# A change to a kernel

A Trainium2 kernel in Tile. Each change is traced through the code before it is run; then its result is given, and at the end why.

## The inputs

From the reference program:

~~~python
D_MODEL = 1024
BATCH = 1
SEQ = 2048
DEPTH = 1
MIX_WIDTH = D_MODEL
HEAD_DIM = 64
ATTN_WIDTH = MIX_WIDTH // 2
ATTN_HEADS = ATTN_WIDTH // HEAD_DIM
SGU_WIDTH = MIX_WIDTH - ATTN_WIDTH
SGU_GROUP_DIM = 64
SGU_GROUPS = SGU_WIDTH // SGU_GROUP_DIM
SGU_CHUNK = 128
DILATED_PATTERNS = ((128, 1), (512, 4), (2048, 16))
BLOCK_Q = 128
ROPE_THETA = 500000.0
ROT_DIM = HEAD_DIM // 4
ROT_HALF = ROT_DIM // 2
D_FF = ((8 * D_MODEL // 3 + 255) // 256) * 256
IN_PROJ_WIDTH = 3 * ATTN_WIDTH + 2 * SGU_WIDTH
RMS_EPS = 1e-6
LN_EPS = 1e-5
kernel_name = "hymba_dilated_attn_gmlp_sandwich_block"
_drawn_inputs = setup_inputs
def setup_inputs(seed: int = 0) -> dict:
    key = jax.random.key(seed)
    ks = jax.random.split(key, 20)
    f32 = jnp.float32
    def nrm(k, shape, scale):
        return jax.random.normal(k, shape, f32) * scale
    def gain(k, width):
        return 1.0 + 0.05 * jax.random.normal(k, (DEPTH, width), f32)
    x = jax.random.normal(ks[0], (BATCH, SEQ, D_MODEL), f32)
    offsets = jax.random.randint(ks[1], (BATCH, 1), 0, 4096, dtype=jnp.int32)
    positions = (jnp.arange(SEQ, dtype=jnp.int32)[None, :] + offsets).astype(jnp.int32)
    return {
        "x": x,
        "positions": positions,
        "pre_mix_norm": gain(ks[2], D_MODEL),
        "w_in": nrm(ks[3], (DEPTH, D_MODEL, IN_PROJ_WIDTH), D_MODEL ** -0.5),
        "sgu_ln_gain": gain(ks[4], SGU_WIDTH),
        "sgu_ln_bias": nrm(ks[5], (DEPTH, SGU_WIDTH), 0.02),
        "sgu_w_spatial": nrm(ks[6], (DEPTH, SGU_GROUPS, SGU_CHUNK, SGU_CHUNK), 0.5 * SGU_CHUNK ** -0.5),
        "sgu_b_spatial": 1.0 + nrm(ks[7], (DEPTH, SGU_GROUPS, SGU_CHUNK), 0.1),
        "attn_out_norm": gain(ks[8], ATTN_WIDTH),
        "sgu_out_norm": gain(ks[9], SGU_WIDTH),
        "w_out": nrm(ks[10], (DEPTH, MIX_WIDTH, D_MODEL), MIX_WIDTH ** -0.5),
        "post_mix_norm": gain(ks[11], D_MODEL),
        "pre_ffn_norm": gain(ks[12], D_MODEL),
        "w_gate": nrm(ks[13], (DEPTH, D_MODEL, D_FF), D_MODEL ** -0.5),
        "w_up": nrm(ks[14], (DEPTH, D_MODEL, D_FF), D_MODEL ** -0.5),
        "w_down": nrm(ks[15], (DEPTH, D_FF, D_MODEL), D_FF ** -0.5),
        "post_ffn_norm": gain(ks[16], D_MODEL),
    }
def setup_inputs(seed=0):
    import zlib
    import numpy as np
    out = dict(_drawn_inputs(seed))
    spreads = {}
    factors = {'sgu_ln_gain': 6.077, 'sgu_ln_bias': 32.533}
    for name, (base, spread) in spreads.items():
        noise = np.random.default_rng([zlib.crc32(name.encode()), seed]).standard_normal(out[name].shape)
        drawn = base * np.exp(spread * noise) if base else spread * noise
        out[name] = __import__('jax').numpy.asarray(drawn.astype(out[name].dtype))
    for name, factor in factors.items():
        out[name] = (out[name] * factor).astype(out[name].dtype)
    return out
~~~

## The kernel

This version passes the check below. Parts that the changes do not touch are left out, as marked.

~~~python
from contextlib import ExitStack
from itertools import islice
import numpy as np
import concourse.bass as bass
import concourse.tile as tile
from concourse import mybir
from concourse.masks import make_identity
F32 = mybir.dt.float32
F32R = mybir.dt.float32r
I32 = mybir.dt.int32
AF = mybir.ActivationFunctionType
ALU = mybir.AluOpType
PSUM = bass.MemoryType.PSUM
DRAM = bass.MemoryType.DRAM
P = 128
SEQ = 2048
DM = 1024
NM = 4
TB = 512
NH = 8
HD = 64
DFF = 2816
NFF = DFF // P
NG = NFF // 2
PROD = (1, 2, 5, 6, 3, 7, 4)
KT = DM // P
# ... lines 27 to 32 left out
    for _ in range(n):
# ... lines 34 to 39 left out
def shape_constants():
# ... lines 41 to 53 left out
    freq = np.float32(500000.0) ** (-np.arange(0, 16, 2, dtype=np.float32) / np.float32(16))
    fcol = np.repeat(freq, 16)[:, None]
    t4 = np.concatenate([m2.T, m2.T, m1.T, m0.T], axis=1)
# ... lines 57 to 62 left out
W_RAW = 3
HP_W = 1000
HP_E = 1000
HP_Q = 200
HP_O = 100
HP_P = -20
# ... lines 69 to 75 stand in the diff
BIG = 3.0e38
# ... lines 77 to 83 stand in the diff
F_RAW = 4
F_SUM = 6
# ... lines 86 to 96 left out
class Body:
    def __init__(self, tc, ctx, t):
        self.tc, self.nc, self.ctx, self.t = tc, tc.nc, ctx, t
        self.const = ctx.enter_context(tc.tile_pool(name="const", bufs=1))
        self.dram = ctx.enter_context(tc.tile_pool(name="scr", bufs=1, space=DRAM))
# ... lines 102 to 104 left out
        self.psv = self.early.enter_context(tc.tile_pool(name="psv", bufs=2, space=PSUM))
        self.tiny = ctx.enter_context(tc.tile_pool(name="tiny", bufs=1))
        self.wp = ctx.enter_context(tc.tile_pool(name="wp", bufs=1))
        self.wr = self.early.enter_context(tc.tile_pool(name="wr", bufs=1))
        d = self.dram
        self.kT = [[d.tile([512, TB], F32, name=f"kT{m}_{s}") for s in range(2)] for m in range(NM)]
        self.qT = [[d.tile([512, TB], F32, name=f"qT{m}_{s}") for s in range(2)] for m in range(NM)]
        self.vD = [d.tile([NH, TB, P], F32, name=f"vD{m}") for m in range(NM)]
        self.wc = [[d.tile([P, 512], F32, name=f"wc{c}_{k}") for k in range(KT)] for c in range(5)]
# ... lines 114 to 118 left out
        self.fD = [d.tile([NFF, P, TB], F32, name=f"fD{m}") for m in range(2)]
        self.fS = [[d.tile([P, TB], F32, name=f"fS{i}_{g}") for g in range(NG)] for i in range(8)]
        self.tS = [[d.tile([P, TB], F32, name=f"tS{i}_{g}") for g in range(NG)] for i in range(8)]
        self.rR = [d.tile([TB], F32, name=f"rR{m}") for m in range(NM)]
        self.aT = [d.tile([4, P, TB], F32, name=f"aT{m}") for m in range(NM)]
        self.sT = [d.tile([4, P, TB], F32, name=f"sT{m}") for m in range(NM)]
        self.x1 = [d.tile([TB, DM], F32, name=f"x1_{m}") for m in range(NM)]
        self.hD = d.tile([KT, 2, P, TB], F32, name="hD")
        self.rA = [d.tile([2 * TB], F32, name=f"rA{x}") for x in range(2)]
    def dma(self, out, in_):
        if out.dtype == F32R:
            out = out.bitcast(F32)
# ... lines 131 to 136 stand in the diff
        y = self.tiny.tile([parts, n], F32, name=name + "_y", tag="rs_y", bufs=5, padded_shape=[P, 32])
        w = self.tiny.tile([parts, n], F32, name=name + "_w", tag="rs_w", bufs=2, padded_shape=[P, 32])
# ... lines 139 to 141 left out
        for _ in range(3):
# ... lines 143 to 146 left out
    def wtile(self, src, perm=False, shape=None, save=None, pool=None, bufs=None):
        nc = self.nc
        pool, bufs = (pool, bufs) if pool else (self.wp, W_SPL)
        raw = self.wr.tile([P, 512], F32, name="w_raw", tag="w_raw", bufs=W_RAW)
        hi = pool.tile([P, 512], F32R, name="w_hi", tag="w_hi", bufs=bufs)
        lo = pool.tile([P, 512], F32R, name="w_lo", tag="w_lo", bufs=bufs)
        dst = raw if shape is None else raw.rearrange("p (a b) -> p a b", a=shape)
        self.dma(dst, src)
        if perm:
            rv = raw.rearrange("p (h a d) -> p a h d", h=8, a=8)
            hv = hi.rearrange("p (a h d) -> p a h d", h=8, a=8)
            lv = lo.rearrange("p (a h d) -> p a h d", h=8, a=8)
        else:
            rv, hv, lv = raw, hi, lo
        with self.tc.high_priority(HP_W):
# ... lines 162 to 168 stand in the diff
        hi = self.wp.tile([P, 512], F32R, name="w_hi", tag="w_hi", bufs=W_SPL)
        lo = self.wp.tile([P, 512], F32R, name="w_lo", tag="w_lo", bufs=W_SPL)
        self.dma(raw, src)
        self.dma(lo, saved)
        with self.tc.high_priority(HP_W):
            if perm:
                self.nc.scalar.copy(hi.rearrange("p (a h d) -> p a h d", h=8, a=8),
                                    raw.rearrange("p (h a d) -> p a h d", h=8, a=8))
            else:
                self.nc.scalar.copy(hi, raw)
        return hi, lo
    def group(self, nk, load, mms, evac, tail=2):
        nc = self.nc
        banks = [self.psd.tile([P, 512], F32, name="d", tag="d") for _ in range(4)]
# ... lines 183 to 192 left out
        ws = [load(k) for k in range(nk - tail, nk)]
        for b in range(4):
            for k in range(nk - tail, nk):
                emit(k, ws[k - nk + tail], b)
            with self.tc.high_priority(HP_E):
# ... lines 198 to 243 left out
        for src, dst in ((s, self.sinD), (c, self.cosD)):
            self.dma(dst.rearrange("i (g t) -> (i g) t", t=P), src)
    def spatial(self, pool):
# ... lines 247 to 253 left out
        for half in range(2):
# ... lines 255 to 258 left out
            lo = wsl[:, 4 * half:4 * half + 4, :].rearrange("p g i -> p (g i)")
            nc.scalar.copy(h, ps)
            nc.vector.tensor_tensor(lo, ps, h.bitcast(F32), ALU.subtract)
        self.wsD = self.dram.tile([P, 2, 8, P], F32, name="wsD")
        self.dma(self.wsD[:, 0], wsh)
        self.dma(self.wsD[:, 1], wsl)
    def prep(self, src, pool, tag, gcol, hi, lo, r=None, first=False):
# ... lines 266 to 288 left out
        for n in range(2):
# ... lines 290 to 293 left out
            for kt in range(4 * n, 4 * n + 4):
# ... lines 295 to 300 left out
                nc.vector.scalar_tensor_tensor(lo[kt], ps, g, hi[kt].bitcast(F32), ALU.mult, ALU.subtract)
                yield
    def stats(self, m, pool):
        nc = self.nc
        ss = self.tiny.tile([P, 2, 4], F32, name="ss", tag="ss", bufs=4)
        for n in range(2):
            for j in range(4):
                xr = pool.tile([P, 512], F32, name="xst", tag="xst", bufs=2)
                self.dma(xr, self.t["x"][0, m * TB + j * P:m * TB + (j + 1) * P, 512 * n:512 * n + 512])
                nc.scalar.activation(self.junk, xr, AF.Square, accum_out=ss[:, n, j:j + 1])
# ... lines 311 to 315 left out
    def ip_load(self, c):
        first, self.seen[c] = not self.seen[c], True
        w_in = self.t["w_in"][0].rearrange("(k p) c -> k p c", p=P)
        if not first:
            return lambda k: self.wcached(w_in[k, :, c * 512:(c + 1) * 512], self.wc[c][k], c < 2)
        return lambda k: self.wtile(w_in[k, :, c * 512:(c + 1) * 512], save=self.wc[c][k])
    def ip_load2(self, c, pool):
        self.seen[c] = True
        w_in = self.t["w_in"][0].rearrange("(k p) c -> k p c", p=P)
        kept = {}
        def load(k):
# ... lines 327 to 333 stand in the diff
        self.h[m] = [[pool.tile([P, TB], F32R, name=n, tag=n, bufs=KT) for _ in range(KT)] for n in ("hh", "hl")]
        return self.h[m]
    def ip_start(self, m, pool, first=False):
        hh, hl = self.ip_tiles(m, pool)
        yield from self.prep(self.t["x"][0, m * TB:(m + 1) * TB], self.ip, ("big", 4), 0, hh, hl, self.r0[m], first)
# ... lines 339 to 351 stand in the diff
        def mms(k, w, b):
            s = slice(b * P, (b + 1) * P)
# ... lines 354 to 361 left out
    def rotary(self, m, pool, tabs, n=1):
        rows = slice(m * TB, (m + 1) * TB)
        cs = pool.tile([P, TB], F32, name="cs", tag="cs", bufs=n)
        sn = pool.tile([P, TB], F32, name="sn", tag="sn", bufs=n)
        for half in range(2):
            for dst, src in ((cs, self.cosD), (sn, self.sinD)):
                self.dma(dst[64 * half:64 * half + 64], src[:, rows].unsqueeze(0).broadcast_to([8, 8, TB]))
        tabs[m] = cs, sn
    def ip_kq(self, m, sec, load, tabs):
        nc, pool, v = self.nc, self.ip, self.nc.vector
        scr = (self.qT, self.kT)[sec][m]
        def evac(b, ps):
            cs, sn = tabs[m]
            oh = pool.tile([P, TB], F32R, name="io", tag="io", bufs=4)
            ol = pool.tile([P, TB], F32R, name="io", tag="io", bufs=4)
            ohv, olv, src = self.s4(oh), self.s4(ol), self.i4(ps)
            if b == 0:
# ... lines 379 to 382 left out
                v.tensor_tensor(w, ps, cs, ALU.mult)
                v.tensor_tensor(w, w, u, ALU.add)
# ... lines 385 to 392 stand in the diff
        def evac(b, ps):
            pv = ps.rearrange("p (h e d) -> p h e d", h=4, e=2)
            for e in range(2):
# ... lines 396 to 402 stand in the diff
        tabs = {}
        self.rotary(m, self.ip, tabs)
# ... lines 405 to 407 left out
    def ip_su(self, m):
# ... lines 409 to 416 left out
        def evac_s(b, ps):
# ... lines 418 to 424 left out
            vh, vl = (pool.tile([P, 4, 512], F32R, name=n, tag="big", bufs=4) for n in ("vh", "vl"))
# ... lines 426 to 432 left out
        def evac_u(b, ps):
            if b == 0:
                part["ug"] = pool.tile([P, 4, 512], F32, name="ug", tag="big", bufs=4)
            nc.scalar.activation(part["ug"][:, b, :], ps, AF.Gelu)
        yield from self.group(KT, self.ip_load(3), self.tok(m), evac_u)
    def ip_gate(self, m):
# ... lines 439 to 446 stand in the diff
            ps = self.psq.tile([P, 512], F32, name="qk", tag="qk")
            for gg in range(2):
# ... lines 449 to 451 left out
                nc.tensor.matmul(o, ws[:, 0, g, :], vh[:, :, c], start=True, stop=False)
                nc.tensor.matmul(o, ws[:, 0, g, :], vl[:, :, c], start=False, stop=False)
                nc.tensor.matmul(o, ws[:, 1, g, :], vh[:, :, c], start=False, stop=True)
# ... lines 455 to 466 left out
        for _ in range(GATE_LAG):
            yield
        for ft in range(4):
            ps = self.psq.tile([P, 512], F32, name="qk", tag="qk")
            for j in range(4):
# ... lines 472 to 478 stand in the diff
        return ap.rearrange("p (r i) -> p i r", r=4)
    @staticmethod
# ... lines 481 to 486 left out
    def stacks(self, x, h):
        nc, pool = self.nc, self.ap
        nkm = 2 * (x + 1)
        def rows(scr):
            return scr.rearrange("(a h d) t -> h a d t", a=8, h=8)[h]
        qs = pool.tile([P, 4, 2, P], F32R, name="qs", tag="qs", bufs=1)
        ql = pool.tile([P, 4, 2, P], F32R, name="ql", tag="ql", bufs=1)
        ks = [pool.tile([P, TB], F32R, name="ks", tag="ks", bufs=4) for _ in range(nkm)]
        for mm in range(2):
            q = self.qT[2 * x + mm]
            for dst, src in ((qs[0:64], q[0]), (qs[64:128], q[0]), (ql[0:64], q[1]), (ql[64:128], q[1])):
                self.dma(dst[:, :, mm, :], rows(src))
        for m in range(nkm):
            for s in range(2):
                self.dma(ks[m][64 * s:64 * s + 64, :], rows(self.kT[m][s]))
        nf = 7 * x
        k1 = pool.tile([P, 8 + x, P], F32R, name="k1", tag="k1", bufs=1, padded_shape=[P, 9, P])
        for m in range(nf // 4, nkm):
            lo = max(nf, 4 * m)
            n = 4 * m + 4 - lo
            nc.gpsimd.tensor_copy(k1[:, lo - nf:lo - nf + n, :].rearrange("p j (r i) -> p j r i", r=4),
                                  ks[m].rearrange("p (r j i) -> p j r i", r=4, j=4)[:, 4 - n:4])
        return ks, k1, nf, qs, ql
    def values(self, x, h):
        pool = self.ap
        nkm = 2 * (x + 1)
        v4 = [pool.tile([P, 4, P], F32R, name="v4", tag="v4", bufs=4) for _ in range(nkm)]
        n0 = 0 if x == 0 else 7
        v1t = pool.tile([P, 8 * (x + 1) - n0, P], F32R, name="v1", tag="v1", bufs=1, padded_shape=[P, 9, P])
        v1 = {n: v1t[:, n - n0, :] for n in range(n0, 8 * (x + 1))}
        for m in range(nkm):
            self.dma(v4[m].rearrange("p r d -> p (r d)"), self.vD[m][h].rearrange("(i r) d -> i (r d)", r=4))
            lo = max(n0, 4 * m)
            cnt = 4 * m + 4 - lo
            if cnt > 0:
                src = self.vD[m][h].rearrange("(j i r) d -> r i j d", r=4, i=32)
                for r in range(4):
                    self.dma(v1t[32 * r:32 * r + 32, lo - n0:lo - n0 + cnt, :], src[r, :, 4 - cnt:4])
        return v4, v1
# ... lines 526 to 534 left out
            v.tensor_tensor(red[0:n], red[0:n], oth[0:n], op)
        return red
# ... lines 537 to 543 stand in the diff
            o = u[1][1] * 256 + u[1][2] * 128
            return a[:, o:o + u[2]]
# ... lines 546 to 567 left out
    def scores(self, x, h, st):
        nc, v, pool = self.nc, self.nc.vector, self.ap
        ks, k1, nf, qs, ql = self.stacks(x, h)
# ... lines 571 to 573 left out
        n0 = 8 * x
# ... lines 575 to 587 left out
        for n in range(max(0, n0 - 1), n0 + 8):
            kq = n - n0
            lo, hi = max(kq, 0), min(kq + 2, 8)
# ... lines 591 to 606 left out
        for us, cm in tiles:
# ... lines 608 to 610 left out
            with self.tc.high_priority(HP_Q):
                for u in us:
                    o = self.uview(u, ps, off)
                    if u[1][0] == "p":
                        n0 = u[1][1]
                        if wide(us, u):
                            o, n0 = ps[:, off:off + 256].rearrange("p (r c) -> p r c", r=4), n0 - 1
# ... lines 618 to 647 left out
    def mix(self, x, h, st, pair):
        nc, v, pool = self.nc, self.nc.vector, self.ap
        tiles, S, macc = st.pop(h)
        v4, v1 = self.values(x, h)
# ... lines 652 to 659 left out
        a1 = pool.tile([P, 1024], F32, name="a1", tag="a1", bufs=1)
        if h % 2 == 0:
            pair["at"] = pool.tile([P, 1024], F32, name="at", tag="at", bufs=1)
            pair["un"] = pool.tile([P, 1024], F32, name="un2", tag="un2", bufs=1)
            pair["rb"] = pool.tile([P, 1024], F32, name="rb", tag="rb", bufs=1)
        at, un2, rb = pair["at"], pair["un"], pair["rb"]
        seen = set()
        cnt = 0
        for phase in range(2):
            sel = [(us, s) for (us, cm), s in zip(tiles, S) if (cm is None) == (phase == 1)]
            banks = [self.psv.tile([P, 512], F32, name="pv", tag="pv") for _ in range(2)]
# ... lines 671 to 681 left out
            def pv(us, ph, pl, phase=phase, banks=banks, first=first, last=last):
                nonlocal cnt
                off = 0
                for u in us:
# ... lines 686 to 690 left out
                    else:
                        parts = []
                        for b in (0, 1):
                            lo, hi = max(u[1][1], 4 * b), min(u[1][2], 4 * b + 4)
# ... lines 695 to 707 left out
            for us, s in sel:
# ... lines 709 to 727 left out
                todo.append((us, ph, pl))
# ... lines 729 to 733 left out
            for b in range(2):
# ... lines 735 to 738 left out
                else:
# ... lines 740 to 742 left out
                    v.tensor_tensor(at[A, c].rearrange("p (i r) -> p r i", r=4),
# ... lines 744 to 748 left out
        dd = self.dram.tile([1024], F32, name=f"dd{x}_{h}")
        self.to_row(red[0:32], dd, "dn")
        self.dma(rb[A], dd.partition_broadcast(64))
        if h % 2 == 1:
            for mm in range(2):
                c = slice(512 * mm, 512 * mm + 512)
# ... lines 755 to 761 stand in the diff
                nc.scalar.activation(un2, at, AF.Square)
                v.tensor_tensor(self.ssq[x], self.ssq[x], un2, ALU.add)
        yield
    def attn_norm(self, x):
        red = self.lanes(self.ssq[x], ALU.add, "an")
# ... lines 767 to 774 stand in the diff
        nc, pool = self.nc, self.ap
# ... lines 776 to 783 stand in the diff
            for dst, src in ((qs[0:64], q[0]), (qs[64:128], q[0]), (ql[0:64], q[1]), (ql[64:128], q[1])):
                self.dma(dst[:, :, mm, :], rows(src))
# ... lines 786 to 801 stand in the diff
            cnt = 4 * m + 4 - lo
            if cnt > 0:
# ... lines 804 to 810 stand in the diff
            us = [("s", r, mm, 2 * x + mm + 1) for mm in range(2)]
            out += [us] if x == 0 else [[u] for u in us]
        for u in range(4):
            out.append([("p", 8 * x + n, max(8 * x + n - 1, 0)) for n in (2 * u, 2 * u + 1)])
        return out
    def tq_scores(self, x, ld, units, md, h2):
        nc, v, pool = self.nc, self.nc.vector, self.ap
        qs, ql, q1, ks = ld[:4]
        M, D = md
        ps = self.psq.tile([P, 512], F32, name="qk", tag="qk")
        s = pool.tile([P, 512], F32, name="S", tag="S", bufs=T_LAG + 4)
        off = 0
        todo = []
        with self.tc.high_priority(HP_Q):
            for u in units:
                if u[0] == "s":
                    _, r, mm, n = u
                    w = n * P
                    left = [t[:, r, mm, :] for t in (qs, ql)]
                    prods = [(ps[:, off:off + w].rearrange("p (m i) -> p m i", i=P), ks[:, 0:n, r * P:(r + 1) * P])]
                    mask, c = self.tq[:, 512 - w:512], (2 * r + mm) * 4 + 2 * h2 + 1
                else:
                    _, n, k0 = u
                    left = [t[:, n - 8 * x, :] for t in q1]
                    w = (n + 1 - k0) * P
                    o = ps[:, off:off + w].rearrange("p (j r i) -> p r j i", r=4, i=32)
                    kv = ks.rearrange("p m (r j i) -> p m r j i", r=4, j=4)
# ... lines 838 to 841 left out
                    mask, c = self.tq[:, 768 - w:768], (n - 8 * x) * 4 + 2 * h2
# ... lines 843 to 845 left out
                todo.append((off, w, mask, c))
# ... lines 847 to 853 left out
    def tq_turn(self, x, units, s, ld):
        nc, v, pool = self.nc, self.nc.vector, self.ap
        v4, v1 = ld[4:]
# ... lines 857 to 860 left out
        elif units[0][0] == "s":
            _, r, mm, n = units[0]
            blocks = [(m, m) for m in range(n)]
            prods = [(v4[m][:, r, :], m * P, 128, ("s", r, mm)) for m in range(n)]
        else:
            (_, na, ka), (_, nb, kb) = units
            blocks, prods, c, src = [], [], 0, 0
            if ka < na:
                blocks.append((0, 0))
                prods.append((v1[ka], 0, 128, ("p", na, 1)))
                c, src = 1, 1
            blocks += [(src, ("m", c, 0)), (src + 1, ("m", c, 1)), (src + 2, c + 2)]
            prods += [(v1[na], c * P, 256, ("p", na, 2)), (v1[nb], (c + 2) * P, 128, ("p", nb, 1))]
        w = len(blocks) * P
        tp = self.psq.tile([P, 512], F32, name="qk", tag="qk")
        with self.tc.high_priority(HP_T):
            for src, dst in blocks:
                i = s[:, src * P:(src + 1) * P]
                if isinstance(dst, int):
                    nc.tensor.transpose(tp[:, dst * P:(dst + 1) * P], i, self.ident)
                else:
                    o = tp[:, dst[1] * P:dst[1] * P + 256].rearrange("p (r n i) -> p r n i", r=4, n=2)
                    nc.tensor.transpose(o[:, :, dst[2], :], i.rearrange("p (r i) -> p r i", r=4), self.ident)
# ... lines 884 to 888 left out
    def tq_heads(self, x):
# ... lines 890 to 892 left out
        ns = sum(b[0][0] == "s" for b in banks)
        loads, weights, stat, outs = {}, {}, {}, {}
        def a_step(i):
            h, b = divmod(i, nb)
# ... lines 897 to 905 stand in the diff
            if h % 2 == 0:
                outs[h // 2] = [pool.tile([P, 4, 2, P], F32, name=n, tag=n, bufs=1) for n in ("a1", "un")]
            return outs[h // 2]
        def pv(i, todo, acc):
            h, b = divmod(i, nb)
            prods, ph, pl = todo
            near = b >= ns
            lst = acc.setdefault((h, near), [self.psv.tile([P, 512], F32, name="pv", tag="pv") for _ in range(2)])
            for vv, c, w, (kind, at, n) in prods:
                if kind == "s":
                    k, lo = at // 2, (at % 2) * 256 + n * P if w == 128 else (at % 2) * 256
                    o = lst[k][:, lo:lo + w]
                    mine = [o, ph[:, c:c + w], pl[:, c:c + w]]
                else:
                    q = at - 8 * x
# ... lines 921 to 927 left out
                with self.tc.high_priority(HP_P):
                    nc.tensor.matmul(mine[0], vv, mine[1], start=first, stop=False, skip_group_check=True)
                    nc.tensor.matmul(mine[0], vv, mine[2], start=False, stop=left[key] == 0, skip_group_check=True)
            if b in (ns - 1, nb - 1):
                A, B = (slice(0, 64), slice(64, 128)) if h % 2 == 0 else (slice(64, 128), slice(0, 64))
                dst = tiles(h)[int(near)] if not near else outs[h // 2][1]
# ... lines 934 to 953 left out
        for i in range(n):
# ... lines 955 to 963 left out
            if i >= PV_LAG and (i - PV_LAG) % (2 * nb) == 2 * nb - 1:
                wait.append([T_END, self.tq_merge(x, (i - PV_LAG) // (2 * nb), stat, outs)])
# ... lines 966 to 974 left out
        drain(self.tq_merge(x, NH // 2 - 1, stat, outs))
# ... lines 976 to 981 left out
    def tq_merge(self, x, pr, stat, outs):
        nc, v, pool = self.nc, self.nc.vector, self.ap
        M, D = stat.pop(pr)
        a1, un = outs.pop(pr)
        T = pool.tile([P, 2, 32], F32, name="tqT", tag="tqT", bufs=1)
# ... lines 987 to 999 stand in the diff
        E = pool.tile([32, 2, 2, 32], F32, name="tqE", tag="tqE", bufs=1)
        v.tensor_tensor(mn, C[:, 0, :, 0:32], C[:, 1, :, 0:32], ALU.min)
        for t in range(2):
            v.tensor_tensor(W[:, t], mn, C[:, t, :, 0:32], ALU.subtract)
        nc.scalar.activation(W, W, AF.Exp)
        for t in range(2):
            v.tensor_tensor(E[:, t], W[:, t], C[:, t, :, 32:64], ALU.mult)
        v.tensor_tensor(mn, E[:, 0], E[:, 1], ALU.add)
        v.reciprocal(mn, mn)
        for t in range(2):
# ... lines 1010 to 1021 stand in the diff
        for half in range(2):
            z = slice(2 * half, 2 * half + 2)
            v.tensor_tensor(a1[:, z], a1[:, z], wb[0][:, z], ALU.mult)
            v.tensor_tensor(un[:, z], un[:, z], wb[1][:, z], ALU.mult)
# ... lines 1026 to 1032 stand in the diff
            sq = a1.rearrange("p r m i -> p (r m i)")
            nc.scalar.activation(sq, at, AF.Square)
            v.tensor_tensor(self.ssq[x], self.ssq[x], sq, ALU.add)
        yield
    def ff_pools(self, pool, apool, ypool, xr):
        self.fp, self.fa, self.yp, self.xr = pool, apool, ypool, xr
    def out_rows(self, m, n_k, load, ops, res, gain, dst, keep):
        nc, v, pool = self.nc, self.nc.vector, self.fp
        y = [self.yp.tile([P, 4, 512], F32, name="y", tag="y", bufs=2) for _ in range(2)]
        ss = self.tiny.tile([P, 2, 4], F32, name="ssy", tag="ssy", bufs=3)
        grow = []
        for n in range(2):
            g = pool.tile([P, 512], F32, name="grow", tag="grow", bufs=1)
            self.dma(g, self.t[gain][0, 512 * n:512 * n + 512].partition_broadcast(P))
            grow.append(g)
        if keep:
# ... lines 1049 to 1055 stand in the diff
                xs[i] = self.xr[0].tile([P, 512], F32, name="xr", tag=self.xr[1], bufs=self.xr[2])
                self.dma(xs[i], res[j * P:(j + 1) * P, 512 * n:512 * n + 512])
        def row(i, r):
# ... lines 1059 to 1065 stand in the diff
        for n in range(2):
            def evac(b, ps, n=n):
# ... lines 1068 to 1070 left out
        for i in range(ahead):
# ... lines 1072 to 1084 left out
        yield
    def out_proj(self, m):
# ... lines 1087 to 1097 stand in the diff
                    self.dma(raw, self.aT[m][kt])
                    v.tensor_tensor(raw, raw, rb, ALU.mult)
                    g = self.gT[:, 8 + kt:9 + kt]
                    nc.scalar.activation(ah[kt], raw, AF.Copy, scale=g)
                    v.scalar_tensor_tensor(al[kt], raw, g, ah[kt].bitcast(F32), ALU.mult, ALU.subtract)
                else:
                    self.dma(raw, self.sT[m][kt - 4])
                    nc.scalar.copy(ah[kt], raw)
                    v.tensor_tensor(al[kt], raw, ah[kt].bitcast(F32), ALU.subtract)
# ... lines 1107 to 1114 left out
    def ffn_prep(self, m):
        pool = self.fp
        ah = [self.fa.tile([P, TB], F32R, name="ah", tag="ah", bufs=KT) for _ in range(KT)]
        al = [self.fa.tile([P, TB], F32R, name="al", tag="al", bufs=KT) for _ in range(KT)]
        self.act = ah, al
        yield from self.prep(self.x1[m], self.fa, ("xs", 1), 16, ah, al, self.r1[m])
    def ffn_up(self, m):
# ... lines 1122 to 1126 left out
        for g in range(NFF // 2):
            cols = slice(256 * g, 256 * g + 256)
            def load(k):
                ks = slice(2 * k, 2 * k + 2)
                return (self.wtile(wg[:, ks, cols], shape=2), self.wtile(wu[:, ks, cols], shape=2))
# ... lines 1132 to 1137 left out
                    out += [(wh[:, s], ah[kt]), (wh[:, s], al[kt]), (wl[:, s], ah[kt])]
                return out
# ... lines 1140 to 1153 stand in the diff
        fh[ff] = pool.tile([P, TB], F32R, name="fh", tag="fh", bufs=nb)
        fl[ff] = pool.tile([P, TB], F32R, name="fl", tag="fl", bufs=nb)
        self.nc.scalar.copy(fh[ff], s)
        self.nc.vector.tensor_tensor(fl[ff], s, fh[ff].bitcast(F32), ALU.subtract)
    def ffn_down(self, m):
        t, pool = self.t, self.fp
# ... lines 1160 to 1166 stand in the diff
        def ops(k, w, b):
            s = slice(b * P, (b + 1) * P)
# ... lines 1169 to 1171 left out
    def split(self, src):
        nc = self.nc
        hi = self.wp.tile([P, 512], F32R, name="w_hi", tag="w_hi", bufs=W_SPL)
        lo = self.wp.tile([P, 512], F32R, name="w_lo", tag="w_lo", bufs=W_SPL)
        hv, lv = hi, lo
        if len(src.shape) == 3:
            hv, lv = (t.rearrange("p (a b) -> p a b", a=src.shape[1]) for t in (hi, lo))
        with self.tc.high_priority(HP_W):
            nc.scalar.copy(hv, src)
            nc.vector.tensor_tensor(lv, src, hv.bitcast(F32), ALU.subtract)
        return hi, lo
    def gain_b(self, i, ps, slot, b=None):
        nc, v, q = self.nc, self.nc.vector, self.nc.gpsimd
        A, B, D, E = (slot(n) for n in range(4))
        with self.tc.high_priority(HP_E):
# ... lines 1187 to 1200 left out
    def st_raw(self, g, n, pool):
        w = self.t[("w_gate", "w_up")[n]][0].rearrange("(k p) c -> p k c", p=P)
        r = []
        for j in range(2):
            r.append((pool.tile([P, 1024], F32, name="raw", tag="raw", bufs=F_RAW) if n == 0 else
# ... lines 1206 to 1210 left out
    def st_prep(self, pool):
# ... lines 1212 to 1215 left out
        def keep(i, kt, src):
            hi = self.hp.tile([P, TB], F32R, name="th", tag="th", bufs=28)
            lo = self.hp.tile([P, TB], F32R, name="tl", tag="tl", bufs=28)
# ... lines 1219 to 1221 left out
        rr = [pool.tile([P, TB], F32, name="rr", tag="rr", bufs=2) for _ in range(2)]
# ... lines 1223 to 1253 left out
    def st_up(self, pool, spool):
        nc, t, v, q = self.nc, self.t, self.nc.vector, self.nc.gpsimd
        for g in range(NG):
# ... lines 1257 to 1259 left out
            for n in range(2):
# ... lines 1261 to 1270 left out
                for i in PROD:
                    hi, lo = self.split(left[i])
# ... lines 1273 to 1301 left out
    def st_down(self, pool):
        nc, t, v, q = self.nc, self.t, self.nc.vector, self.nc.gpsimd
        wd = t["w_down"][0].rearrange("(k p) c -> k p c", p=P)
        slots = [pool.tile([P, 4, 512], F32, name="sl", tag="sl", bufs=4) for _ in range(4)]
# ... lines 1306 to 1311 left out
            r = self.rw.tile([P, 2, 512], F32, name="raw", tag="raw", bufs=F_RAW)
# ... lines 1313 to 1317 left out
        def rows(blk, js, r):
            dst = t["out"][0, (2 + blk) * TB:(3 + blk) * TB]
            for j in js:
                for n in range(2):
                    xr = pool.tile([P, 512], F32, name="xr", tag="xr", bufs=4)
                    self.dma(xr, self.x1[2 + blk][j * P:(j + 1) * P, 512 * n:512 * n + 512])
                    yj = slots[[s for s in ends if ends[s] == (blk, n)][0]][:, j, :]
# ... lines 1325 to 1344 left out
        for i in PROD:
            banks = [self.psf.tile([P, 512], F32, name="d", tag="d", bufs=6) for _ in range(4)]
            def mm(b, k, w):
# ... lines 1348 to 1384 left out
        for _ in g:
# ... lines 1386 to 1392 left out
def merge(a, na, b, nb):
    drain(_merge(a, na, b, nb))
def build(tc, t):
    with ExitStack() as ctx:
# ... lines 1397 to 1399 left out
        ip = ipx.enter_context(tc.tile_pool(name="ip", bufs=1, side="left"))
        b.ip = ip
        with tc.tile_pool(name="sp", bufs=1, side="right") as sp:
            with tc.tile_pool(name="su", bufs=1) as su:
# ... lines 1404 to 1414 left out
            with tc.tile_pool(name="su2", bufs=1) as su:
# ... lines 1416 to 1420 left out
        def attn(x, setup):
            atx = ExitStack()
            at = atx.enter_context(tc.tile_pool(name="at", bufs=1, side="right"))
            setup(at)
            b.ssq = [at.tile([P, 1024], F32, name="ssq")] * 2
            return atx
        def tq_heads(x):
            yield from b.tq_heads(x)
            yield from b.attn_norm(x)
        def heads(x):
            st, pair = {}, {}
            yield from b.scores(x, 0, st)
            for h in range(NH):
                ahead = b.scores(x, h + 1, st) if h + 1 < NH else iter(())
                for step in b.mix(x, h, st, pair):
                    yield
                    if step:
                        next(ahead, None)
                        yield
# ... lines 1440 to 1453 stand in the diff
        ipx.close()
# ... lines 1455 to 1473 stand in the diff
            sp = b.st_prep(pp)
            merge(d1, 49 - ST_AT, chain(islice(sp, 20), call(b.st_first), sp), 29)
# ... lines 1476 to 1478 left out
        with tc.tile_pool(name="up", bufs=1, side="left") as up:
            with tc.tile_pool(name="us", bufs=1, side="right") as us:
                drain(b.st_up(up, us))
        with tc.tile_pool(name="dn", bufs=1, side="left") as dn:
# ... lines 1483 to 1486 left out
def kernel(**inputs):
# ... lines 1488 to 1491 left out
    for name in _INS:
        a = np.ascontiguousarray(inputs[name])
        arrays[f"in_{name}"] = a
        args[name] = nc.dram_tensor(f"in_{name}", a.shape, mybir.dt.from_np(a.dtype), kind="ExternalInput").ap()
# ... lines 1496 to 1503 left out
~~~

## The check

Each version is built for the chip and then run in the instruction-level simulator with its race detector on. The run must end, and the outputs must be finite and agree with the reference within bounds. A version can fail by a data race, a semaphore race, a deadlock, NaN or inf, wrong values, a read of memory that it has not written, or a refusal by the build. The simulator fills memory that was never written with NaN and refuses most reads of bytes that still belong to an earlier tile. Tile gives a tile its slot at its first write; tiles of one tag take their slots in the order in which the code first writes them, while other ready work may be reordered; a deadlock over slots is found when the kernel is built.

## Change 1, to the kernel above

~~~diff
--- before.py
+++ after.py
@@ -69,7 +69,7 @@
 WARM = 24
 W_KEPT = 10
 SU_AT = 1
-XR = 1
+T_BUF = 5
 T_LAG = 2
 T_END = 3
 HP_T = 0
@@ -77,7 +77,7 @@
 PV_LAG = 1
 GATE_LAG = 1
 PV_BUF = 3
-R1 = 1.2
+R0 = 1.25
 R2 = 1.1
 W_SPL = 4
 ST_AT = 10
@@ -131,6 +131,12 @@
         if in_.dtype == F32R:
             in_ = in_.bitcast(F32)
         self.nc.sync.dma_start(out, in_)
+    def put(self, out, in_):
+        if out.dtype == F32R:
+            out = out.bitcast(F32)
+        if in_.dtype == F32R:
+            in_ = in_.bitcast(F32)
+        self.nc.gpsimd.dma_start(out, in_)
     def rstd(self, ss, n, inv_n, eps, name, parts=P):
         v = self.nc.vector
         a = self.tiny.tile([parts, n], F32, name=name + "_a", tag="rs_a", bufs=2, padded_shape=[P, 32])
@@ -162,7 +168,7 @@
             nc.scalar.copy(hv, rv)
             nc.vector.tensor_tensor(lv, rv, hv.bitcast(F32), ALU.subtract)
         if save is not None:
-            self.dma(save, lo)
+            self.put(save, lo)
         return hi, lo
     def wcached(self, src, saved, perm):
         raw = self.wr.tile([P, 512], F32, name="w_raw", tag="w_raw", bufs=W_RAW)
@@ -327,7 +333,7 @@
             kept[k] = self.wtile(w_in[k, :, c * 512:(c + 1) * 512], perm=c < 2, pool=pool, bufs=W_KEPT)
             return kept[k]
         def again(k):
-            self.dma(self.wc[c][k], kept[k][1])
+            self.put(self.wc[c][k], kept[k][1])
             return kept.pop(k)
         return load, again
     def ip_tiles(self, m, pool):
@@ -339,13 +345,13 @@
     def ip_keep(self, m):
         for k in range(KT):
             for i in range(2):
-                self.dma(self.hD[k, i], self.h[m][i][k])
+                self.put(self.hD[k, i], self.h[m][i][k])
                 yield
     def ip_again(self, m):
         h = self.ip_tiles(m, self.ip)
         for k in range(KT):
             for i in range(2):
-                self.dma(h[i][k], self.hD[k, i])
+                self.put(h[i][k], self.hD[k, i])
             yield
     def tok(self, m):
         hh, hl = self.h[m]
@@ -385,8 +391,8 @@
                 src = self.i4(w)
             nc.scalar.copy(ohv, src)
             v.tensor_tensor(olv, src, ohv.bitcast(F32), ALU.subtract)
-            self.dma(scr[0][b * P:(b + 1) * P, :], oh)
-            self.dma(scr[1][b * P:(b + 1) * P, :], ol)
+            self.put(scr[0][b * P:(b + 1) * P, :], oh)
+            self.put(scr[1][b * P:(b + 1) * P, :], ol)
         yield from self.group(KT, load, self.feat(m), evac)
     def ip_v(self, m, load):
         nc, pool, v = self.nc, self.ip, self.nc.vector
@@ -396,7 +402,7 @@
                 vo = pool.tile([P, 4, 2, HD], F32R, name="io", tag="io", bufs=4)
                 nc.scalar.copy(vo[:, :, e, :], pv[:, :, e, :])
                 v.tensor_tensor(vo[:, :, 1 - e, :], pv[:, :, e, :], vo[:, :, e, :].bitcast(F32), ALU.subtract)
-                self.dma(self.vD[m][e::2, b * P:(b + 1) * P, :].rearrange("h p d -> p h d"),
+                self.put(self.vD[m][e::2, b * P:(b + 1) * P, :].rearrange("h p d -> p h d"),
                          vo.rearrange("p h s d -> p h (s d)"))
         yield from self.group(KT, load, self.tok(m), evac)
     def ip_qkv(self, m):
@@ -439,8 +445,7 @@
         nc, pool, v = self.nc, self.ip, self.nc.vector
         part = self.su.pop(m)
         vh, vl, ug = part["vh"], part["vl"], part["ug"]
-        ws = pool.tile([P, 2, 8, P], F32R, name="ws", tag="big", bufs=4)
-        self.dma(ws, self.wsD)
+        ws = self.ws
         for _ in range(GATE_LAG):
             yield
         for g2 in range(4):
@@ -472,7 +477,7 @@
                 nc.tensor.transpose(ps[:, j * P:(j + 1) * P], ug[:, j, ft * P:(ft + 1) * P], self.ident)
             o = pool.tile([P, TB], F32, name="io", tag="io", bufs=4)
             nc.scalar.activation(o, ps, AF.Copy, scale=self.gT[:, 12 + ft:13 + ft])
-            self.dma(self.sT[m][ft], o)
+            self.put(self.sT[m][ft], o)
             yield
     @staticmethod
     def s4(ap):
@@ -537,7 +542,7 @@
     def to_row(self, src, dst, name):
         t = self.tiny.tile([32, 32], F32, name=name + "_w", tag="ln_w", bufs=2)
         self.nc.vector.transpose(t, src)
-        self.dma(dst.rearrange("(b a) -> b a", a=32), t)
+        self.put(dst.rearrange("(b a) -> b a", a=32), t)
     @staticmethod
     def qview(u, a):
         if u[1][0] == "s":
@@ -755,7 +760,7 @@
                 v.tensor_tensor(at[:, c], at[:, c], un2[:, c], ALU.add)
                 t3 = at[:, c].rearrange("p (i r) -> p r i", r=4)
                 v.tensor_tensor(t3, t3, rb.rearrange("p (r m i) -> p r m i", r=4, m=2)[:, :, mm, :], ALU.mult)
-                self.dma(self.aT[2 * x + mm][h // 2], at[:, c])
+                self.put(self.aT[2 * x + mm][h // 2], at[:, c])
             if h == 1:
                 nc.scalar.activation(self.ssq[x], at, AF.Square)
             else:
@@ -767,8 +772,11 @@
         r = self.rstd(red[0:32], 32, 1.0 / 512, RMS_EPS, "an", parts=32)
         self.to_row(r, self.rA[x], "an")
         yield
-    def tq_pools(self, pool):
+    def tq_pools(self, x, pool):
         self.ap, self.lt = pool, "at"
+        if x == 0:
+            self.ws = pool.tile([P, 2, 8, P], F32R, name="ws")
+            self.dma(self.ws, self.wsD)
         self.tq = pool.tile([P, C_END - C_T4], F32, name="cstq")
         self.dma(self.tq, self.t["consts"][:, C_T4:C_END])
     def tq_load(self, x, h):
@@ -776,8 +784,8 @@
         nkm = 2 * (x + 1)
         def rows(scr):
             return scr.rearrange("(a h d) t -> h a d t", a=8, h=8)[h]
-        qs = pool.tile([P, 4, 2, P], F32R, name="qs", tag="qs", bufs=2)
-        ql = pool.tile([P, 4, 2, P], F32R, name="ql", tag="ql", bufs=2)
+        qs = pool.tile([P, 4, 2, P], F32R, name="qs", tag="qs", bufs=1)
+        ql = pool.tile([P, 4, 2, P], F32R, name="ql", tag="ql", bufs=1)
         ks = pool.tile([P, nkm, TB], F32R, name="ks", tag="ks", bufs=2)
         for mm in range(2):
             q = self.qT[2 * x + mm]
@@ -786,16 +794,20 @@
         for m in range(nkm):
             for s in range(2):
                 self.dma(ks[64 * s:64 * s + 64, m, :], rows(self.kT[m][s]))
-        q1 = []
-        for src in (qs, ql):
+        return [qs, ql, None, ks, None, None]
+    def tq_near(self, x, h, ld):
+        nc, pool = self.nc, self.ap
+        nkm = 2 * (x + 1)
+        ld[2] = []
+        for src in ld[:2]:
             d = pool.tile([P, 8, P], F32R, name="q1", tag="q1", bufs=2)
             for mm in range(2):
                 nc.gpsimd.tensor_copy(d[:, 4 * mm:4 * mm + 4, :].rearrange("p j (r i) -> p j r i", r=4),
                                       src[:, :, mm, :].rearrange("p r (j i) -> p j r i", j=4))
-            q1.append(d)
-        v4 = [pool.tile([P, 4, P], F32R, name="v4", tag="v4", bufs=2 * nkm) for _ in range(nkm)]
+            ld[2].append(d)
+        v4 = [pool.tile([P, 4, P], F32R, name="v4", tag="v4", bufs=4) for _ in range(nkm)]
         n0 = 0 if x == 0 else 7
-        v1t = pool.tile([P, 8 * (x + 1) - n0, P], F32R, name="v1", tag="v1", bufs=2)
+        v1t = pool.tile([P, 8 * (x + 1) - n0, P], F32R, name="v1", tag="v1", bufs=2 - x)
         for m in range(nkm):
             self.dma(v4[m].rearrange("p r d -> p (r d)"), self.vD[m][h].rearrange("(i r) d -> i (r d)", r=4))
             lo = max(n0, 4 * m)
@@ -804,7 +816,7 @@
                 src = self.vD[m][h].rearrange("(j i r) d -> r i j d", r=4, i=32)
                 for r in range(4):
                     self.dma(v1t[32 * r:32 * r + 32, lo - n0:lo - n0 + cnt, :], src[r, :, 4 - cnt:4])
-        return qs, ql, q1, ks, v4, {n: v1t[:, n - n0, :] for n in range(n0, 8 * (x + 1))}
+        ld[4:] = v4, {n: v1t[:, n - n0, :] for n in range(n0, 8 * (x + 1))}
     def tq_banks(self, x):
         out = []
         for r in range(4):
@@ -897,9 +909,10 @@
             if b == 0:
                 if h == 0:
                     loads[0] = self.tq_load(x, 0)
+                self.tq_near(x, h, loads[h])
                 if h % 2 == 0:
                     stat[h // 2] = [pool.tile([P, 32], F32, name=n, tag=n, bufs=2) for n in ("tqM", "tqD")]
-            if b == 1 and h + 1 < NH:
+            if b == ns + 1 and h + 1 < NH:
                 loads[h + 1] = self.tq_load(x, h + 1)
             weights[i] = self.tq_scores(x, loads[h], banks[b], stat[h // 2], h % 2)
         def tiles(h):
@@ -987,13 +1000,13 @@
         v.transpose(T[:, 0, :], M)
         v.transpose(T[:, 1, :], D)
         rr = self.dram.tile([P, 64], F32, name=f"rr{x}_{pr}")
-        self.dma(rr, T.rearrange("p s i -> p (s i)"))
+        self.put(rr, T.rearrange("p s i -> p (s i)"))
         C = pool.tile([32, 2, 2, 64], F32, name="tqC", tag="tqC", bufs=1)
         rv = rr.rearrange("(q h t) e -> t q h e", h=2, t=2)
-        self.dma(C[:, 1], rv[1])
+        self.put(C[:, 1], rv[1])
         rn = rr.rearrange("(q a h t) e -> t a q h e", a=4, h=2, t=2)
         for a in range(4):
-            self.dma(C[8 * a:8 * a + 8, 0], rn[0, a])
+            self.put(C[8 * a:8 * a + 8, 0], rn[0, a])
         yield
         mn = pool.tile([32, 2, 32], F32, name="tqm", tag="tqm", bufs=1)
         W = pool.tile([32, 2, 2, 32], F32, name="tqW", tag="tqW", bufs=1)
@@ -1010,12 +1023,12 @@
             v.tensor_tensor(W[:, t], W[:, t], mn, ALU.mult)
         ww = self.dram.tile([2, 2, 1024], F32, name=f"ww{x}_{pr}")
         for a in range(4):
-            self.dma(ww.rearrange("t h (q a i) -> a q (t h) i", a=4, i=32)[a],
+            self.put(ww.rearrange("t h (q a i) -> a q (t h) i", a=4, i=32)[a],
                      W[8 * a:8 * a + 8].rearrange("q t h i -> q (t h) i"))
         wb = [pool.tile([P, 4, 2, P], F32, name=n, tag=n, bufs=1) for n in ("ws", "wn")]
         for t in range(2):
             for h2 in range(2):
-                self.dma(wb[1 - t][64 * h2:64 * h2 + 64].rearrange("p r m i -> p (r m i)"),
+                self.put(wb[1 - t][64 * h2:64 * h2 + 64].rearrange("p r m i -> p (r m i)"),
                          ww[t, h2].partition_broadcast(64))
         yield
         at = pool.tile([P, 1024], F32, name="at", tag="at", bufs=1)
@@ -1026,7 +1039,7 @@
         for mm in range(2):
             c = slice(512 * mm, 512 * mm + 512)
             v.tensor_tensor(at[:, c].rearrange("p (i r) -> p r i", r=4), un[:, :, mm, :], a1[:, :, mm, :], ALU.add)
-            self.dma(self.aT[2 * x + mm][pr], at[:, c])
+            self.put(self.aT[2 * x + mm][pr], at[:, c])
         if pr == 0:
             nc.scalar.activation(self.ssq[x], at, AF.Square)
         else:
@@ -1049,7 +1062,7 @@
             sk = self.tiny.tile([P, 2, 4], F32, name="ssk", tag="ssk", bufs=3)
         xs = {}
         todo = [(n, j) for n in range(2) for j in range(4)]
-        ahead = self.xr[2]
+        ahead = self.xr[3]
         def fetch(i):
             if i < 8:
                 n, j = todo[i]
@@ -1059,7 +1072,7 @@
             n, j = todo[i]
             yj = y[n][:, j, :]
             v.scalar_tensor_tensor(yj, yj, r, xs[i], ALU.mult, ALU.add)
-            self.dma(dst[j * P:(j + 1) * P, 512 * n:512 * n + 512], yj)
+            self.put(dst[j * P:(j + 1) * P, 512 * n:512 * n + 512], yj)
             if keep:
                 nc.scalar.activation(self.junk, yj, AF.Square, accum_out=sk[:, n, j:j + 1])
             fetch(i + ahead)
@@ -1087,11 +1100,11 @@
         nc, t, v, pool = self.nc, self.t, self.nc.vector, self.fp
         ah = [self.fa.tile([P, TB], F32R, name="ah", tag="ah", bufs=KT) for _ in range(KT)]
         al = [self.fa.tile([P, TB], F32R, name="al", tag="al", bufs=KT) for _ in range(KT)]
-        rb = pool.tile([P, TB], F32, name="rbw", tag="tmp", bufs=4)
+        rb = pool.tile([P, TB], F32, name="rbw", tag="tmp", bufs=T_BUF)
         order = [4, 5, 6, 7, 0, 1, 2, 3]
         with self.tc.high_priority(HP_O):
             for kt in order:
-                raw = pool.tile([P, TB], F32, name="araw", tag="tmp", bufs=4)
+                raw = pool.tile([P, TB], F32, name="araw", tag="tmp", bufs=T_BUF)
                 if kt < 4:
                     if kt == 0:
                         self.dma(rb, self.rA[m // 2][(m % 2) * TB:(m % 2 + 1) * TB].partition_broadcast(P))
@@ -1140,14 +1153,14 @@
             hold = {}
             def evac(b, ps, g=g, hold=hold):
                 if b < 2:
-                    s = pool.tile([P, TB], F32, name="sil", tag="tmp", bufs=4)
+                    s = pool.tile([P, TB], F32, name="sil", tag="tmp", bufs=T_BUF)
                     nc.scalar.activation(s, ps, AF.Silu)
                     hold[b] = s
                 else:
                     s = hold[b - 2]
                     v.tensor_tensor(s, ps, s, ALU.mult)
                     ff = 2 * g + b % 2
-                    self.dma(self.fD[m][ff], s)
+                    self.put(self.fD[m][ff], s)
             yield from self.group(KT // 2, load, feat, evac, tail=1)
     def fsplit(self, ff, s, pool, nb):
         fh, fl = self.f
@@ -1160,7 +1173,7 @@
         wd = t["w_down"][0].rearrange("(k p) c -> k p c", p=P)
         fh, fl = self.f
         def load_d(k, n):
-            s = pool.tile([P, TB], F32, name="araw", tag="tmp", bufs=4)
+            s = pool.tile([P, TB], F32, name="araw", tag="tmp", bufs=T_BUF)
             self.dma(s, self.fD[m][k])
             self.fsplit(k, s, pool, 2)
             return self.wtile(wd[k, :, 512 * n:512 * n + 512]) + (fh[k], fl[k])
@@ -1440,14 +1453,14 @@
                 for _ in ahead:
                     yield
             yield from b.attn_norm(x)
-        atx = attn(0, b.tq_pools)
+        atx = attn(0, lambda pool: b.tq_pools(0, pool))
         G = 8 + 2 * GATE_LAG
         g0 = b.ip_gate(0)
         w1 = chain(b.ip_su(1), b.ip_again(0), _merge(b.ip_su(0), 10, b.ip_gate(1), G), islice(g0, GATE_LAG + 4),
                    _merge(b.ip_start(2, ip), 16, g0, GATE_LAG + 4), b.ip_su(2),
                    _merge(b.ip_qkv(2), 30, b.ip_gate(2), 2 * G), b.ip_start(3, ip), b.ip_su(3),
                    _merge(b.ip_qkv(3), 30, b.ip_gate(3), 2 * G))
-        merge(w1, 4 * 50 + 24 + 4 * G, tq_heads(0), 133 * R1)
+        merge(w1, 4 * 50 + 24 + 4 * G, tq_heads(0), 133 * R0)
         atx.close()
         atx = attn(1, b.attn_pools)
         b.sbufs = 12
@@ -1455,19 +1468,19 @@
         ffx, fax = ExitStack(), ExitStack()
         ff = ffx.enter_context(tc.tile_pool(name="ff", bufs=1, side="left"))
         fa = fax.enter_context(tc.tile_pool(name="fa", bufs=1, side="left"))
-        b.ff_pools(ff, fa, ff, (ff, "xr", 1))
+        b.ff_pools(ff, fa, ff, (ff, "tmp", T_BUF, 3))
         merge(chain(b.out_proj(0), b.out_proj(1), b.ffn_prep(0), b.ffn_up(0),
                     _merge(b.ffn_down(0), 49, b.ffn_prep(1), 12), b.ffn_up(1)), 269, heads(1), (8 * 29 + 1) * R2)
         atx.close()
         with tc.tile_pool(name="ob", bufs=1, side="right") as ob:
-            b.ff_pools(ff, fa, ff, (ob, "xr", 8))
+            b.ff_pools(ff, fa, ff, (ob, "xr", 8, 8))
             drain(b.out_proj(2))
-            b.ff_pools(ff, ob, ob, (ob, "xr", 8))
+            b.ff_pools(ff, ob, ob, (ob, "xr", 8, 8))
             drain(b.out_proj(3))
         fax.close()
         b.hp = ctx.enter_context(tc.tile_pool(name="hp", bufs=1, side="right"))
         b.rw = ctx.enter_context(tc.tile_pool(name="rw", bufs=1, side="right"))
-        b.ff_pools(ff, None, ff, (ff, "tmp", 4))
+        b.ff_pools(ff, None, ff, (ff, "tmp", T_BUF, T_BUF - 1))
         with tc.tile_pool(name="pp", bufs=1, side="right") as pp:
             d1 = b.ffn_down(1)
             drain(islice(d1, ST_AT))
~~~

### Trace

1. Hunks in order.
 - Constants: `XR` goes, `T_BUF = 5` comes; `R1` becomes `R0 = 1.25`.
 - `put`: a DMA issued on `nc.gpsimd`, same bitcasts as `dma`.
 - `wtile`, `again`, `ip_keep`, `ip_again`, `ip_kq`, `ip_v`, gate stores, `to_row`, `mix`, `tq_merge`, row stores and `fD` stores move to `put`.
 - `ip_gate`: `ws` becomes `self.ws` instead of a `big` tile of pool `ip`.
 - `tq_pools(x, pool)`: at x = 0 allocates `self.ws` [P,2,8,P] in pool `at`, name `ws`, no tag.
 - `tq_load`: `qs`, `ql` to 1 buffer; returns a six-entry list. `tq_near` makes q1, v4, v1.
 - `a_step`: `tq_near` at b == 0, next load at b == ns+1.
 - `tmp` buffers 4 to 5; `xr` gets a fourth entry for the look-ahead, and rides on `tmp` in the attention phase.
 - Merge weight and calls adapted.

2. Constants. The printed use of `R1` is `133 * R1`, now `133 * R0`. No printed line reads `XR`. `T_BUF` is a module constant, defined before any use.

3. Is `put` legal everywhere? The Trainium skill's DMA page reserves transpose for SP/ACT and ties casts to GpSimd. Both sides are viewed as F32 after the bitcast, so there is neither cast nor transpose, and no PSUM operand appears. `oh`, `lo`, `kept[k][1]`, `T`, `W`, `yj` are all SBUF tiles. Tile records these accesses like any other and waits on completion, so `rr` written and then read in `tq_merge`, both on the Pool queue, is ordered by a semaphore and does not rest on queue order. This closes.

4. `qs` with one buffer, x = 0. `nb` far banks: four r values give 4 banks of two units, so ns = 4, then 4 near banks, nb = 8. Head 0: load and `tq_near` at b = 0; the far banks 0..3 read `qs`, `ql`; the near banks read `q1`. The next load falls at b = 5, when every reader of `qs` of head 0 (banks 0..3 and the two Pool copies at b = 0) has been written in the code. Head 7: `h + 1 < NH` stops it. `ks` has 2 buffers, so head 0's near banks 5..7 keep theirs while head 1's is filled. This closes.

5. `tq_near`. `ld[:4]` gives qs, ql, q1, ks; `ld[4:]` gives v4, v1, set at b = 0 before bank 0's scores. q1: two tiles per head against 2 buffers; head 1's first write comes after head 0's last near scores. v4: nkm = 2 per head, bufs 4, two heads. v1: bufs = 2 - 0 = 2. The lagging turns and pv of head 0 can finish while head 1 begins. Indices match the old ones.

6. `tmp` and `xr`. `rb`, `araw`, `sil` and the x rows are all [P,512] F32, so sharing is by equal shape. `self.xr[3]` exists in each of the four calls: 3, 8, 8, 4. In `out_rows` `xs[i]` is released after row i's `scalar_tensor_tensor`, then `fetch(i + ahead)` takes one more; 3 of 5 are held. In `ffn_down` the `araw` loads precede the rows in code, apart from left-out lines. Closed as far as printed.

7. `self.ws` lifetime. All four gates run within `w1`, and `atx.close()` comes after the merge. `wsD` is written by `spatial`, whose call sits in left-out lines; the old gate read the same tensor. Pool lifetime is not a fault.

8. Which tag does `self.ws` have? It is `pool.tile([P, 2, 8, P], F32R, name="ws")`, without `tag`. The default tag is the tile's name. So the tag is `ws`, with the pool's `bufs=1`.

9. Does another tile of pool `at` use that tag? `tq_merge` has `wb = [pool.tile([P, 4, 2, P], F32, name=n, tag=n, bufs=1) for n in ("ws", "wn")]`, where `pool` is `self.ap`, set by `tq_pools` to the same pool. So both have tag `ws`, one slot, sized to the larger (8192 bytes against 4096). Before the change the gate's `ws` had tag `big` in pool `ip`, so the clash is new.

10. Consequence at the first merge. `self.ws` takes the slot at its DMA in `tq_pools`. Its release depends on all its accessors, the last being the gate matmuls of `ip_gate(3)`, at the end of `w1`. `tq_merge(0, 0)` starts after head 1's last pv, near a quarter of `tq_heads(0)`; its `put(wb[1 - t]...)` into `ws` (t = 1) is the first write and must wait for `ip_gate(3)`.

11. Can `ip_gate(3)` run without that merge? The merge's later steps read `a1` and `un` with `wb`. Those have `bufs=1`, so pair 1's `a1` and `un` cannot be first written until merge 0 has finished. Head 2's evacuation into them then stands, holding its `pv` banks (`psv`, bufs 2). Head 2's near `pv` pair must wait for those, so its pv products stop, and the `ph`/`pl` tiles (`PV_BUF` = 3) fill behind them.

12. The gate takes its banks by `self.psq.tile(..., tag="qk")`, the tag used by `tq_scores` and `tq_turn`. Tiles of one tag are first written in code order, and the interleaving puts pair 1 of heads before the gates of blocks 2 and 3. Once stalled turns cannot get `ph` slots to leave their `qk` banks, later `qk` tiles cannot be first written, the gate's among them. So merge 0 waits for `ip_gate(3)`, `ip_gate(3)` for a `qk` slot, that slot for head 2 or 3, and these for merge 0. Reordering of other ready work does not open this ring, since its links are slots, first written in code order within a tag, and data that later steps read.

13. Space. `ws` moves 8 KiB into `at`, which loses qs and ql copies (2 × 4 KiB) at x = 0. The total cannot be formed from the printed lines.

14. Weighing. The riskiest item is the `ws` tag shared by a tile that lives through the whole phase and one that each merge needs. It is met when the schedule is built, independent of timing. The one uncertain point is the default tag. Nothing else printed fails. Forecast: deadlock over slots.

Verdict before the run: it deadlocks (chance of passing: 18 in 100).

### Result

The version deadlocked.

~~~text
DeadlockException: Deadlock detected!
Tile cs_4264 (needed by I-4266, InstDMACopy from kernel.py::133) is waiting for a slot of tag 'cs' (without tag= or offset=, a tile's tag is its name) of pool 'ip' (bufs=1); all of that tag's slots are held by lng_3696.
Tile sn_4265 (needed by I-4267, InstDMACopy from kernel.py::133) is waiting for a slot of tag 'sn' (without tag= or offset=, a tile's tag is its name) of pool 'ip' (bufs=1); all of that tag's slots are held by lnb_3697.
Tile ws_3368 (needed by I-3372, InstDMACopy from kernel.py::139) is waiting for a slot of tag 'ws' (without tag= or offset=, a tile's tag is its name) of pool 'at' (bufs=1); all of that tag's slots are held by ws_1751.
Tile a1_3388 (needed by I-3390, InstTensorCopy from kernel.py::954) is waiting for a slot of tag 'a1' (without tag= or offset=, a tile's tag is its name) of pool 'at' (bufs=1); all of that tag's slots are held by a1_2259.
Tile pv_3428 (needed by I-3430, InstMatmult from kernel.py::942) is waiting for a slot of tag 'pv' (without tag= or offset=, a tile's tag is its name) of pool 'psv' (bufs=2); all of that tag's slots are held by pv_3175, pv_3176.
Tile qs_3773 (needed by I-3776, InstDMACopy from kernel.py::133) is waiting for a slot of tag 'qs' (without tag= or offset=, a tile's tag is its name) of pool 'at' (bufs=1); all of that tag's slots are held by qs_3301.
Tile ql_3774 (needed by I-3778, InstDMACopy from kernel.py::133) is waiting for a slot of tag 'ql' (without tag= or offset=, a tile's tag is its name) of pool 'at' (bufs=1); all of that tag's slots are held by ql_3302.
Tile v1_4075 (needed by I-4077, InstDMACopy from kernel.py::133) is waiting for a slot of tag 'v1' (without tag= or offset=, a tile's tag is its name) of pool 'at' (bufs=2); all of that tag's slots are held by v1_2963, v1_3510.
[cut]
~~~

## Trying a fix

Steps 8 to 12 found this fault. The message's third line shows it: `ws_3368` of `tq_merge` waits for tag `ws` of pool `at` (bufs=1), held by `ws_1751`, the gate's `self.ws`. The other lines queue; the message is cut. The gate's tile needs its own tag.

~~~diff
--- before.py
+++ after.py
@@ -776,5 +776,5 @@
         self.ap, self.lt = pool, "at"
         if x == 0:
-            self.ws = pool.tile([P, 2, 8, P], F32R, name="ws")
+            self.ws = pool.tile([P, 2, 8, P], F32R, name="wsg", tag="wsg")
             self.dma(self.ws, self.wsD)
         self.tq = pool.tile([P, C_END - C_T4], F32, name="cstq")
~~~

With tag `wsg` the first merge writes `ws` without waiting for `ip_gate(3)`, so the ring has lost a link. Pool `at` grows by 4096 bytes over the failing version, since the shared slot had 8192. Against the passing kernel the 8192 bytes of the gate tile equal the two dropped copies of `qs` and `ql`, so space should hold. A second ring through the single `qs` slot, or a fault in the later phase, remains possible. Chance of passing: 77 in 100.

The patched version passed the check.

The run confirms that the clash over tag `ws` was the fault: the build now orders all instructions, and the version passes in the simulator (it was not run on a chip). The patch cures it and adds no order; it gives up 4096 bytes of sharing per partition. Renaming the `ws` of `wb` would serve equally. The wait that the try calls "The message's third line" is the third "Tile" line, the fourth line printed.

## Why change 1 failed

A tile without `tag=` or `offset=` takes its name as its tag, as the message itself states, and tiles of one tag in one pool share that tag's `bufs` slots. With one slot, the later tile's first write waits for the last use of the earlier one. In the kernel before the change the gate tile had `tag="big"` in pool `ip`, so the `ws` of `tq_merge` in pool `at` had its slot to itself.

On a chip. The build stops while the instructions are being ordered, so no program exists and nothing reaches a chip.

The trace in hindsight. Steps 8 to 10 decided it. The message settles step 14's doubt about the default tag; that the holder's last reader is in `ip_gate(3)` follows from the code.

Step 11's chain fits the printed waits for `a1` and `pv`; the filling of `ph` and `pl` behind them is not in the printed part. Step 12's closing of the ring through `qk` rested on left-out lines, and no printed wait names that tag. The pass after the rename alone shows that the shared slot was a needed link of the ring, without showing the route of the others.

Step 13 is false in "`ws` moves 8 KiB into `at`" as a net cost: in the failing version the 8192-byte slot is shared with the 4096-byte `wb` tile, so that tag adds 4096 bytes to `at`, against the 8192 bytes that `qs` and `ql` give back. In the patched version the gate tile adds its full 8192 bytes, equal to what they give back at x = 0.

The single `qs` slot, the shared `tmp` tag and the DMAs moved to `put` passed with the patched version.

To carry over. When a tile enters a pool, compare its tag, or its name where `tag=` and `offset=` are absent, with every tag used in that pool: with `bufs=1`, a long-lived tile under the same tag shuts out the short-lived one until its last reader. That is a deadlock where this reader in turn waits for work that needs the short-lived tile.
